# A change to a kernel

A Trainium2 kernel in raw Bass. Each change is traced through the code before it is run; then its result is given, and at the end why.

## The inputs

From the reference program:

~~~python
D_MODEL = 1024
BATCH = 1
SEQ = 512
DEPTH = 1
DEC_BATCH = 1
DEC_SEQ = 1024
PAST_LEN = 128
H_RET = 8
DK_RET = 64
DV_RET = 64
RET_CHUNK = 128
H_MLA = 4
MLA_Q_RANK = 256
MLA_KV_RANK = 128
MLA_NOPE = 128
MLA_ROPE = 64
MLA_V = 128
Q_BLOCK = 128
ROPE_BASE = 10000.0
D_MIX = H_RET * DV_RET + H_MLA * MLA_V
D_IN = 2 * H_RET * DK_RET + 2 * H_RET * DV_RET + MLA_Q_RANK + MLA_KV_RANK + MLA_ROPE
N_GROUPS = 4
EXPERTS_PER_GROUP = 8
N_EXPERTS = N_GROUPS * EXPERTS_PER_GROUP
TOP_K = 2
D_EXPERT = 512
MOE_BLOCK = 128
EPS = 1e-6
kernel_name = 'hymba_retnet_mla_hmoe_encoder'
_drawn_inputs = setup_inputs
def setup_inputs(seed: int = 0) -> dict:
    key = jax.random.key(seed)
    ks = jax.random.split(key, 20)
    f32 = jnp.float32
    nrm = lambda k, shape, scale: jax.random.normal(k, shape, f32) * scale
    base_decay = -(5.0 + jnp.arange(H_RET, dtype=f32)) * math.log(2.0)
    return {
        'x_prompt': nrm(ks[0], (BATCH, SEQ, D_MODEL), 1.0),
        'x_sample': nrm(ks[1], (DEC_BATCH, DEC_SEQ, D_MODEL), 1.0),
        'g_mix': 1.0 + nrm(ks[2], (DEPTH, D_MODEL), 0.01),
        'w_in': nrm(ks[3], (DEPTH, D_MODEL, D_IN), D_MODEL ** -0.5),
        'ret_log_decay': base_decay[None, None, :] + nrm(ks[4], (DEPTH, 2, H_RET), 0.1),
        'ret_gn_g': 1.0 + nrm(ks[5], (DEPTH, H_RET * DV_RET), 0.01),
        'mla_q_norm_g': 1.0 + nrm(ks[6], (DEPTH, MLA_Q_RANK), 0.01),
        'w_q_up': nrm(ks[7], (DEPTH, MLA_Q_RANK, H_MLA * (MLA_NOPE + MLA_ROPE)), MLA_Q_RANK ** -0.5),
        'mla_kv_norm_g': 1.0 + nrm(ks[8], (DEPTH, MLA_KV_RANK), 0.01),
        'w_kv_up': nrm(ks[9], (DEPTH, MLA_KV_RANK, H_MLA * (MLA_NOPE + MLA_V)), MLA_KV_RANK ** -0.5),
        'w_out': nrm(ks[10], (DEPTH, D_MIX, D_MODEL), D_MIX ** -0.5),
        'g_ffn': 1.0 + nrm(ks[11], (DEPTH, D_MODEL), 0.01),
        'w_router_group': nrm(ks[12], (DEPTH, D_MODEL, N_GROUPS), D_MODEL ** -0.5),
        'w_router_expert': nrm(ks[13], (DEPTH, D_MODEL, N_EXPERTS), D_MODEL ** -0.5),
        'w_exp_gate': nrm(ks[14], (DEPTH, N_EXPERTS, D_MODEL, D_EXPERT), D_MODEL ** -0.5),
        'w_exp_up': nrm(ks[15], (DEPTH, N_EXPERTS, D_MODEL, D_EXPERT), D_MODEL ** -0.5),
        'w_exp_down': nrm(ks[16], (DEPTH, N_EXPERTS, D_EXPERT, D_MODEL), D_EXPERT ** -0.5),
        'g_final': 1.0 + nrm(ks[17], (D_MODEL,), 0.01),
    }
def setup_inputs(seed=0):
    import zlib
    import numpy as np
    out = dict(_drawn_inputs(seed))
    spreads = {}
    factors = {'g_mix': 3.03,
     'ret_gn_g': 5.763,
     'mla_q_norm_g': 8.0,
     'mla_kv_norm_g': 7.256,
     'g_ffn': 3.097,
     'g_final': 5.744}
    for name, (base, spread) in spreads.items():
        noise = np.random.default_rng([zlib.crc32(name.encode()), seed]).standard_normal(out[name].shape)
        drawn = base * np.exp(spread * noise) if base else spread * noise
        out[name] = __import__('jax').numpy.asarray(drawn.astype(out[name].dtype))
    for name, factor in factors.items():
        out[name] = (out[name] * factor).astype(out[name].dtype)
    return out
~~~

## The kernel

This version passes the check below. Parts that the changes do not touch are left out, as marked.

~~~python
from contextlib import ExitStack
import numpy as np
import concourse.bass as bass
from concourse import mybir
F32 = mybir.dt.float32
F32R = mybir.dt.float32r
BF16 = mybir.dt.bfloat16
I32 = mybir.dt.int32
U32 = mybir.dt.uint32
ALU = mybir.AluOpType
ACT = mybir.ActivationFunctionType
AX = mybir.AxisListType
P = 128
D = 1024
KD = D // P
SEQS = ((0, 4), (4, 8))
TILES = 12
TOK = TILES * P
HR, DR = 8, 64
# ... lines 20 to 29 left out
        self.eng, self.sem, self.per, self.base, self.n = eng, sem, per, 0, 0
# ... lines 31 to 35 left out
        ins.then_inc(self.sem, 1)
        self.n += 1
    def settle(self):
        self.eng.wait_ge(self.sem, self.base + self.n)
    def chain(self, ins):
        self.done(ins)
        self.settle()
def pairs(eng, tiles, body):
    for half in (0, 1):
        body(0, half, False)
    with eng.Fori(1, tiles // 2 - 1) as r:
        for half in (0, 1):
            body(r, half, False)
    for half in (0, 1):
        body(tiles // 2 - 1, half, half == 1)
def settle_waits(eng, tick):
    eng.sem_inc(tick, 1)
def three_passes(pe, out, st_hi, st_lo, mv_hi, mv_lo, first, last):
    pe.matmul(out, st_hi, mv_hi, start=first, stop=False)
    pe.matmul(out, st_hi, mv_lo, start=False, stop=False)
    return pe.matmul(out, st_lo, mv_hi, start=False, stop=last)
def phase_sems(nc, ctx):
    sems = []
    def clear():
        nc.clear_and_free_semaphores(sems)
        nc.all_engine_barrier()
    ctx.callback(clear)
    return sems
# ... lines 64 to 70 stand in the diff
        sems = phase_sems(nc, ctx)
        def sem(name):
            return phase_sem(nc, sems, "a_" + name)
        N = TILES
        NST = 6
        HW = DR // 2
        w_hi, w_lo = sb("w_hi", [P, 3, KD, 512], F32R), sb("w_lo", [P, 3, KD, 512], F32R)
        x_sb = sb("x_sb", [P, 2, D])
        xT_hi, xT_lo = sb("xT_hi", [P, 2, D], F32R), sb("xT_lo", [P, 2, D], F32R)
        late = sb("late", [P, NST, 512])
        st = sb("st", [P, N, HR, DR])
        wqT = sb("wqT", [P, HR, P])
        dmat = sb("dmat", [P, 2, HR // 2, P])
        rope_sb = sb("rope_sb", [P, N, 2, DR])
        part1, part2 = sb("part1", [P, 512]), sb("part2", [P, 512])
        tok = sb("tok", [P, HR, 2, DR])
        kv = sb("kv", [P, 2, 1024])
        qd, qs = sb("qd", [P, HR, P]), sb("qs", [P, HR, P])
        c_tok, ct = sb("c_tok", [P, 512]), sb("ct", [P, 512])
        gn_row, gq_row, gkv_row = sb("gn_row", [P, RW]), sb("gq_row", [P, QRANK]), sb("gkv_row", [P, KVRANK])
        ident = sb("ident", [P, P])
        g_col, eps = sb("g_col", [P, KD]), sb("eps", [P, 1])
        index, rate, wk = sb("index", [P, 4]), sb("rate", [P, 2, HR]), sb("wk", [P, 2, HR])
        rate2, dec = sb("rate2", [P, HR]), sb("dec", [P, HR])
        ssq, root, rstd = sb("ssq", [P, N]), sb("root", [P, N]), sb("rstd", [P, N])
        cssq, croot, crs = sb("cssq", [P, 2]), sb("croot", [P, 2]), sb("crs", [P, 2])
        c_junk = [sb("c_junk0", [P, QRANK], BF16), sb("c_junk1", [P, KVRANK], BF16)]
        kr1, kr2 = sb("kr1", [P, DR]), sb("kr2", [P, DR])
        vm, var, ort, rs = (sb(n, [P, HR]) for n in ("vm", "var", "ort", "rs"))
        k_tok = tok[:].rearrange("p h a d -> p (h a d)")[:, 0:512]
        stage = [late[:, i] for i in range(NST)]
        gate = [late[:, i] for i in range(2)]
        sc = late[:, 2:4].rearrange("p a (b i) -> p a b i", b=HR // 2)
        o_sb, retT = late[:, 4], late[:, 5]
        early = qd[:].rearrange("p h i -> p (h i)")
        junk = early[:, 0:512].bitcast(BF16)
        dist = early[:, 512:768].rearrange("p (a i) -> p a i", a=2)
        dtmp = early[:, 768:896]
        spans = early[:, 896:1024]
        kw = qs[:].rearrange("p h (a d) -> p h a d", a=2)
        bank = [ctx.enter_context(nc.psum_tensor(f"a_p{i}", [P, 512], F32)) for i in range(8)]
        pK, pV, pX, pT, pS = bank[0:2], bank[2:4], bank[4:6], bank[6], bank[7]
        pQ, pG, pC, pO = bank[0], bank[1], bank[2], bank[3]
        V, K, Q, C, G = range(5)
        COLS = {Q: (0, RW), K: (RW, RW), V: (2 * RW, RW), G: (3 * RW, RW), C: (4 * RW, CW)}
        SLOT = {K: 0, V: 1, Q: 2, G: 0, C: 1}
        def piece(m):
            g, k = m // KD, m % KD
            c0, w = COLS[g]
            return k, slice(c0, c0 + w), w_hi[:, SLOT[g], k, 0:w], w_lo[:, SLOT[g], k, 0:w], stage[m % NST][:, 0:w]
        s_const, s_tabs, s_eps = sem("const"), sem("tabs"), sem("eps")
# ... lines 122 to 127 stand in the diff
        s_pk, s_turn, s_krot, s_kw, s_kt, s_ktev = (sem(n) for n in ("pk", "turn", "krot", "kw", "kt", "ktev"))
        s_own, s_ownev, s_scan, s_zero = sem("own"), sem("ownev"), sem("scan"), sem("zero")
        s_kvst = [sem("kvst0"), sem("kvst1")]
        s_rate, s_exps, s_lin, s_dm, s_wk = sem("rate"), sem("exps"), sem("lin"), sem("dm"), sem("wk")
        s_kv = [sem("kv0"), sem("kv1")]
        s_pq, s_qrot, s_qt, s_qd, s_qs = (sem(n) for n in ("pq", "qrot", "qt", "qd", "qs"))
        s_ps, s_sc, s_o, s_osq, s_var, s_ort, s_rs, s_nrm = (
            sem(n) for n in ("ps", "sc", "o", "osq", "var", "ort", "rs", "nrm"))
        s_ret, s_rt, s_rtev, s_rst = sem("ret"), sem("rt"), sem("rtev"), sem("rst")
        s_pc, s_csq, s_croot, s_cinv, s_crs, s_kr, s_krr, s_ctok, s_ct, s_ctev, s_cst = (
            sem(n) for n in ("pc", "csq", "croot", "cinv", "crs", "kr", "krr", "ctok", "ct", "ctev", "cst"))
        s_pg, s_gate, s_gate2 = sem("pg"), sem("gate"), sem("gate2")
        def last_of(t):
            return any(t == first + tiles - 1 for first, tiles in SEQS)
        def first_of(t):
            return any(t == first for first, _ in SEQS)
        scan_steps = []
        for first, tiles in SEQS:
            for t in range(first, first + tiles):
                if t > first and not last_of(t):
                    scan_steps.append((t, slice(0, DR), t, t + 1))
                if last_of(t):
                    scan_steps += [(t, slice(DR, P), i + 1, i) for i in range(t - 2, first - 1, -1)]
        TAIL = sum(1 for step in scan_steps if step[0] == N - 1)
        def states_ready(t):
            seq_end = next(first + tiles for first, tiles in SEQS if t < first + tiles)
            return 2 * sum(1 for step in scan_steps if step[0] < seq_end)
        block = ctx.enter_context(nc.Block())
        @block.sync
        def _(sp):
            w_v = w_in.rearrange("(p k) n -> p k n", k=KD)
# ... lines 159 to 166 stand in the diff
                    sp.wait_ge(s_wlo, m - NST + 1)
                sp.dma_start(raw, w_v[:, k, cols]).then_inc(s_raw[m % NST], 16)
            def keep_kv(t):
                sp.wait_ge(s_ktev, t + 1)
                sp.wait_ge(s_vc, t + 1)
                sp.dma_start(mid[t][:, 0:1024], kv[:, t % 2, :]).then_inc(s_kvst[t % 2], 16)
            def load_kv(t):
                sp.wait_ge(s_kvst[t % 2], 16 * N // 2)
                if t < 2:
                    sp.wait_ge(s_own, N - 1 + t)
# ... lines 177 to 182 stand in the diff
            for m in range(NST):
                load_w(m)
            load_x(1)
            for m in range(NST, 2 * KD):
                load_w(m)
            load_x(2)
            sp.dma_start(rope_sb[:].rearrange("p t a d -> p t (a d)"),
                         rope.rearrange("t p a d -> p t (a d)")).then_inc(s_const, 16)
            sp.dma_start(dist, dist_d).then_inc(s_tabs, 16)
            sp.dma_start(spans, span_d).then_inc(s_tabs, 16)
            sp.dma_start(index[:], index_d).then_inc(s_tabs, 16)
            sp.dma_start(rate[:].rearrange("p a h -> p (a h)"),
                         log_decay.rearrange("a h -> (a h)").partition_broadcast(P)).then_inc(s_tabs, 16)
            for a in range(2):
                sp.dma_start(rate2[a * DR:(a + 1) * DR, :], log_decay[a].partition_broadcast(DR)).then_inc(s_tabs, 16)
            sp.dma_start(gq_row[:], g_q.partition_broadcast(P)).then_inc(s_tabs, 16)
# ... lines 199 to 217 stand in the diff
            sp.wait_ge(s_cst, 16 * N)
        @block.gpsimd
        def _(pool):
            nc.gpsimd.memset(eps[:], EPS).then_inc(s_eps, 1)
            w_v = w_in.rearrange("(p k) n -> p k n", k=KD)
            for m in range(2 * KD, 5 * KD):
                k, cols, _, _, raw = piece(m)
# ... lines 225 to 230 stand in the diff
            def finish(t):
                pool.wait_ge(s_nrm, t + 1)
                pool.wait_ge(s_gate2, t + 1)
                nc.gpsimd.tensor_tensor(o_sb, o_sb, gate[t % 2], ALU.mult).then_inc(s_ret, 1)
            def keep(t):
                pool.wait_ge(s_rtev, t + 1)
                pool.dma_start(mixT[t][:, 0:RW], retT).then_inc(s_rst, 16)
            for t in range(N):
                if t >= 2:
                    keep(t - 2)
# ... lines 241 to 246 stand in the diff
            pool.wait_ge(s_rst, 16 * N)
        @block.tensor
        def _(pe):
            def transpose_x(n):
                pe.wait_ge(s_x[n % 2], 16 * (n // 2 + 1))
                if n:
                    pe.wait_ge(s_lo, 2 * n)
                for b in range(2):
                    for j in range(4):
                        k = 4 * b + j
                        ins = pe.transpose(pX[b][:, j * P:(j + 1) * P], x_sb[:, n % 2, k:D:KD], ident[:])
                    ins.then_inc(s_xt, 1)
            def project(g, n, out, ks):
                w = COLS[g][1]
                for k in ks:
                    if n == (0 if g in (V, K) else N):
                        pe.wait_ge(s_wlo, g * KD + k + 1)
                    rows = slice(k * P, (k + 1) * P)
                    ins = three_passes(pe, out[:, 0:w], xT_hi[:, n % 2, rows], xT_lo[:, n % 2, rows],
                                       w_hi[:, SLOT[g], k, 0:w], w_lo[:, SLOT[g], k, 0:w], k == 0, k == KD - 1)
                return ins
            def own_state(t):
                pe.wait_ge(s_krot, t + 1)
                if t:
                    pe.wait_ge(s_ktev, t)
                for j in range(4):
                    ins = pe.transpose(pT[:, j * P:(j + 1) * P], k_tok[:, j * P:(j + 1) * P], ident[:])
                ins.then_inc(s_kt, 1)
# ... lines 275 to 320 left out
                ins.then_inc(s_rt, 1)
            def turn_queries(t, r):
                if r == 0:
                    pe.wait_ge(s_qrot, t + 1)
                    if t >= 2:
                        pe.wait_ge(s_rtev, t - 1)
                    elif t == 1:
                        pe.wait_ge(s_ctev, 1)
                    else:
                        pe.wait_ge(s_ktev, N)
                else:
                    pe.wait_ge(s_qd, 2 * t + 1)
                for j in range(4):
                    h = 4 * r + j
                    ins = pe.transpose(pT[:, j * P:(j + 1) * P], tok[:, h].rearrange("p a d -> p (a d)"), ident[:])
                ins.then_inc(s_qt, 1)
            def turn_latent(t):
                pe.wait_ge(s_ctok, t + 1)
                pe.wait_ge(s_qd, 2 * t + 2)
                for j in range(4):
                    ins = pe.transpose(pT[:, j * P:(j + 1) * P], c_tok[:, j * P:(j + 1) * P], ident[:])
                ins.then_inc(s_ct, 1)
            low, high = range(KD // 2), range(KD // 2, KD)
            pe.wait_ge(s_const, 32)
            transpose_x(0)
            for t in range(N):
                pe.wait_ge(s_lo, 2 * (t + 1))
# ... lines 348 to 354 stand in the diff
                if t >= 2:
                    pe.wait_ge(s_krot, t - 1)
# ... lines 357 to 363 stand in the diff
                    pe.wait_ge(s_krot, N - 1)
                project(Q, n, pQ, range(KD)).then_inc(s_pq, 1)
                if t:
                    scores(t - 1, 0)
                else:
                    own_state(N - 1)
                if t >= 2:
                    turn(t - 2)
                if t:
                    pe.wait_ge(s_ctok, t)
                else:
                    pe.wait_ge(s_vev, N - 1)
                project(C, n, pC, low)
                if t:
                    scores(t - 1, 1)
                project(C, n, pC, high).then_inc(s_pc, 1)
# ... lines 380 to 388 stand in the diff
                else:
                    pe.wait_ge(s_krot, N)
                project(G, n, pG, low)
                if t + 1 < N:
                    turn_queries(t, 1)
                else:
                    scores(t, 0)
                project(G, n, pG, high).then_inc(s_pg, 1)
                if t + 1 == N:
                    scores(t, 1)
                turn_latent(t)
            turn(N - 2)
            outputs(N - 1)
            turn(N - 1)
        @block.scalar
        def _(act):
# ... lines 405 to 410 stand in the diff
                if m < 2 * KD:
                    act.wait_ge(s_raw[m % NST], 16 * (m // NST + 1))
                else:
                    act.wait_ge(s_raw2[m % NST], 16 * ((m - 2 * KD) // NST + 1))
                if m // KD == C:
                    act.wait_ge(s_pv, N)
                if m // KD == G:
                    act.wait_ge(s_pk, N)
                nc.scalar.activation(hi, raw, ACT.Copy, scale=g_col[:, k:k + 1]).then_inc(s_whi, 1)
            def square(t):
                act.wait_ge(s_x[t % 2], 16 * (t // 2 + 1))
                one = slice(t, t + 1)
                if t:
                    act.wait_ge(s_root, t)
                nc.scalar.activation(junk, x_sb[:, t % 2, :], ACT.Square, accum_out=ssq[:, one]).then_inc(s_sq, 1)
                act.wait_ge(s_sq, t + 1)
                nc.scalar.activation(root[:, one], ssq[:, one], ACT.Sqrt, bias=eps[:, 0:1],
                                     scale=1.0 / D).then_inc(s_root, 1)
            def take_values(t):
                act.wait_ge(s_pv, t + 1)
                act.wait_ge(s_rstd, t + 1)
                if t >= 2:
                    act.wait_ge(s_kvst[t % 2], 16 * (t // 2))
                    act.wait_ge(s_own, t - 1)
                nc.scalar.activation(kv[:, t % 2, 512:1024], pV[t % 2][:], ACT.Copy,
                                     scale=rstd[:, t:t + 1]).then_inc(s_vev, 1)
            def take_keys(t):
# ... lines 438 to 448 left out
            def tables():
# ... lines 450 to 453 left out
                for d in range(2):
                    nc.scalar.activation(wk[:, d, :], rate[:, d, :], ACT.Exp, scale=index[:, d:d + 1])
                nc.scalar.activation(dec[:], rate2[:], ACT.Exp, scale=-float(P))
                for h in range(HR):
                    ins = nc.scalar.activation(wqT[:, h, :], spans, ACT.Exp, scale=rate2[:, h:h + 1])
# ... lines 459 to 494 left out
                    act.wait_ge(s_wlo, 5 * KD)
                nc.scalar.activation(o_sb, pO[:], ACT.Square).then_inc(s_osq, 1)
            def root_out(t):
                act.wait_ge(s_var, t + 1)
                nc.scalar.activation(ort[:], var[:], ACT.Sqrt, bias=eps[:, 0:1], scale=1.0 / DR).then_inc(s_ort, 1)
            def take_gate(t):
                act.wait_ge(s_pg, t + 1)
                if t >= 2:
                    act.wait_ge(s_ret, t - 1)
                else:
                    act.wait_ge(s_wlo, 5 * KD)
                nc.scalar.activation(gate[t % 2], pG[:], ACT.Silu, scale=rstd[:, t:t + 1]).then_inc(s_gate, 1)
            def take_latent(t):
                act.wait_ge(s_ct, t + 1)
                if t:
                    act.wait_ge(s_cst, 16 * t)
                nc.scalar.copy(ct[:], pT[:]).then_inc(s_ctev, 1)
            act.wait_ge(s_const, 32)
            act.wait_ge(s_eps, 1)
            hi_of_x(0)
            for m in range(KD):
                split_w(m)
            square(0)
            for m in range(KD, KD + 4):
                split_w(m)
            hi_of_x(1)
            for m in range(KD + 4, 2 * KD):
                split_w(m)
# ... lines 523 to 530 stand in the diff
                elif t == 2:
                    decays()
                take_values(t)
                take_keys(t - 1)
                take_own(t - 1)
                if 3 <= t <= 10:
                    split_w(2 * KD + t - 3)
            for m in range(C * KD, (C + 1) * KD):
                split_w(m)
            for t in range(N):
                if t == 0:
                    take_keys(N - 1)
                    take_own(N - 1)
                    for m in range(G * KD, (G + 1) * KD):
                        split_w(m)
                if t >= 2:
                    take_turned(t - 2)
                latent_norm(t)
# ... lines 549 to 556 stand in the diff
                take_gate(t)
                take_latent(t)
            take_turned(N - 2)
            square_out(N - 1)
            root_out(N - 1)
            take_turned(N - 1)
        @block.vector
        def _(dve):
            def lo_of_x(n):
# ... lines 566 to 571 stand in the diff
                k, _, hi, lo, raw = piece(m)
                dve.wait_ge(s_whi, m + 1)
                nc.vector.scalar_tensor_tensor(out=lo, in0=raw, scalar=g_col[:, k:k + 1], in1=hi.bitcast(F32),
                                               op0=ALU.mult, op1=ALU.subtract).then_inc(s_wlo, 1)
            def invert(t):
                one = slice(t, t + 1)
                dve.wait_ge(s_root, t + 1)
                nc.vector.reciprocal(rstd[:, one], root[:, one]).then_inc(s_rstd, 1)
            def center(t):
                v3 = kv[:, t % 2, 512:1024].rearrange("p (h d) -> p h d", h=HR)
                dve.wait_ge(s_vev, t + 1)
                if t:
                    dve.wait_ge(s_vc, t)
                nc.vector.tensor_reduce(vm[:], v3, AX.X, ALU.add).then_inc(s_vm, 1)
                dve.wait_ge(s_vm, t + 1)
                nc.vector.scalar_tensor_tensor(out=v3, in0=vm[:].unsqueeze(2).broadcast_to([P, HR, DR]),
                                               scalar=-1.0 / DR, in1=v3, op0=ALU.mult, op1=ALU.add).then_inc(s_vc, 1)
            def rotate(n, src):
                t = n % N
                cos, sin = (rope_sb[:, t, a, :].unsqueeze(1).broadcast_to([P, HR, DR]) for a in range(2))
                x3, a3, b3 = (y.rearrange("p (h d) -> p h d", h=HR) for y in (src, part1[:], part2[:]))
                one = rstd[:, t:t + 1]
                dve.wait_ge(s_const, 48)
                dve.wait_ge(s_rstd, t + 1)
                nc.vector.scalar_tensor_tensor(out=a3, in0=x3, scalar=one, in1=cos, op0=ALU.mult, op1=ALU.mult)
                nc.vector.scalar_tensor_tensor(out=b3[:, :, 0:HW], in0=x3[:, :, HW:DR], scalar=one,
                                               in1=sin[:, :, 0:HW], op0=ALU.mult, op1=ALU.mult)
                nc.vector.scalar_tensor_tensor(out=b3[:, :, HW:DR], in0=x3[:, :, 0:HW], scalar=one,
# ... lines 600 to 605 left out
            def turn_keys(t):
                dve.wait_ge(s_pk, t + 1)
# ... lines 608 to 645 left out
            def decays():
                for h in range(HR):
                    if h:
                        dve.wait_ge(s_lin, 2 * h)
                    nc.vector.tensor_scalar(dtmp, dist[:, 0], rate[:, 0, h:h + 1], None, ALU.mult).then_inc(s_lin, 1)
                    dve.wait_ge(s_lin, 2 * h + 1)
                    nc.vector.scalar_tensor_tensor(out=dmat[:, h % 2, h // 2, :], in0=dist[:, 1],
# ... lines 653 to 715 left out
                dve.wait_ge(s_ort, t + 1)
                if t:
                    dve.wait_ge(s_nrm, t)
                nc.vector.reciprocal(rs[:], ort[:]).then_inc(s_rs, 1)
                dve.wait_ge(s_rs, t + 1)
                dve.wait_ge(s_var, t + 1)
                nc.vector.tensor_tensor(o_sb.rearrange("p (h d) -> p h d", h=HR),
                                        pO[:].rearrange("p (h d) -> p h d", h=HR),
                                        rs[:].unsqueeze(2).broadcast_to([P, HR, DR]), ALU.mult).then_inc(s_nrm, 1)
            dve.wait_ge(s_const, 32)
            lo_of_x(0)
            for m in range(KD):
                split_w(m)
            invert(0)
            for m in range(KD, KD + 4):
                split_w(m)
            lo_of_x(1)
            for m in range(KD + 4, 2 * KD):
                split_w(m)
            invert(1)
            center(0)
            for first, tiles in SEQS:
                nc.vector.memset(st[0:DR, first], 0.0)
                nc.vector.memset(st[DR:P, first + tiles - 1], 0.0).then_inc(s_zero, 1)
            dve.wait_ge(s_zero, 2)
            dve.wait_ge(s_tabs, 144)
            for t in range(1, N):
                turn_keys(t - 1)
# ... lines 744 to 751 stand in the diff
                center(t)
                scan(t - 1, 0)
                if 3 <= t <= 10:
                    split_w(2 * KD + t - 3)
            for m in range(C * KD, (C + 1) * KD):
                split_w(m)
            for t in range(N):
                if t == 0:
                    turn_keys(N - 1)
                    weigh_keys(N - 1)
                else:
                    decayed(t - 1, 0)
                turn_queries(t)
                if t:
                    decayed(t - 1, 1)
                else:
                    for m in range(G * KD, (G + 1) * KD):
                        split_w(m)
                latent(t)
# ... lines 771 to 778 stand in the diff
                if t < TAIL // 2:
                    scan(N - 1, t)
            decayed(N - 1, 0)
            decayed(N - 1, 1)
            spread(N - 1)
            normalise(N - 1)
W_QN, W_KT, W_VT, W_QR, W_CAT = 0, 1024, 1536, 2048, 2560
def phase_latent(nc, mid, w_cat, w_out, rope, ident_d, mixT, w_fold):
    SCALE = float(NOPE + ROPE) ** -0.5
    BLK = TILES // 4
    with ExitStack() as ctx:
        def sb(name, shape, dt=F32):
            return ctx.enter_context(nc.sbuf_tensor("c_" + name, shape, dt))
        sems = phase_sems(nc, ctx)
        def sem(name):
            return phase_sem(nc, sems, "c_" + name)
        ident = sb("ident", [P, P])
        angles = sb("angles", [P, TILES, 2, DR])
        work = sb("work", [P, 4096])
        w_hi, w_lo = sb("w_hi", [P, W_CAT], F32R), sb("w_lo", [P, W_CAT], F32R)
        key_hi, key_lo = sb("key_hi", [P, 2, TOK], F32R), sb("key_lo", [P, 2, TOK], F32R)
        v_hi, v_lo = sb("v_hi", [P, TILES, P], F32R), sb("v_lo", [P, TILES, P], F32R)
        q_hi, q_lo = sb("q_hi", [P, HM, TOK], F32R), sb("q_lo", [P, HM, TOK], F32R)
        qr = sb("qr", [P, HM, TOK], F32R)
        pT_hi, pT_lo = sb("pT_hi", [P, 4096], F32R), sb("pT_lo", [P, 4096], F32R)
        part1, part2 = sb("part1", [P, 2, HM, DR]), sb("part2", [P, 2, HM, DR])
        rot = sb("rot", [P, 2, 2, HM, 2 * DR])
        oT = sb("oT", [P, 2, 512])
# ... lines 807 to 841 left out
        def bank_free(u, i):
            for v in range(u - 1, -1, -1):
                if banks(u)[i] in banks(v):
                    return done[v] + banks(v).index(banks(u)[i]) + 1
# ... lines 846 to 848 left out
        def _(sp):
            sp.dma_start(w_raw, w_cat).then_inc(s_w, 16)
            for t in range(3):
                sp.dma_start(stage[t], mid[t][:, M_CT:M_CT + 512]).then_inc(s_ct[t], 16)
            sp.dma_start(ident[:], ident_d).then_inc(s_const, 16)
            sp.dma_start(angles[:].rearrange("p t a d -> p t (a d)"),
                         rope.rearrange("t p a d -> p t (a d)")).then_inc(s_const, 16)
            for t in range(3, TILES):
                sp.wait_ge(s_clo, t - 2)
                sp.dma_start(stage[t % 3], mid[t][:, M_CT:M_CT + 512]).then_inc(s_ct[t % 3], 16)
# ... lines 859 to 866 left out
            for g, (s, h, b) in enumerate(groups):
                sp.wait_ge(s_oev, g + 1)
                sp.dma_start(mixT.rearrange("t p (e i) -> e p t i", e=8)[4 + h][:, 4 * b:4 * b + 4, :],
# ... lines 870 to 1269 left out
def phase_mix(nc, mixT, x_all, w_out, w_fold, g_ffn, w_rg, w_re, ident_d, route_d, blocks_d, x_mid, h_rows, table,
              gates, blocks, n_pairs, s_tick, s_tock, raw, s_raw0, w_exp, shares):
    with ExitStack() as ctx:
# ... lines 1273 to 1275 left out
        def sem(name):
            return phase_sem(nc, sems, "d_" + name)
# ... lines 1278 to 1280 left out
        before, ones = route[:, 2 * NE:2 * NE + P], route[:, 2 * NE + P:]
        stage = sb("stage", [P, 3, D])
        w_hi, w_lo = sb("w_hi", [P, KD, D], F32R), sb("w_lo", [P, KD, D], F32R)
        w_r = sb("w_r", [P, KD, NG + NE])
        g_row = sb("g_row", [P, D])
        eps = sb("eps", [P, 1])
        mx, xr = sb("mx", [P, 2, D]), sb("xr", [P, 2, D])
        mT_hi, mT_lo = sb("mT_hi", [P, 2, D], F32R), sb("mT_lo", [P, 2, D], F32R)
        x2, h_sb, hT = sb("x2", [P, 2, D]), sb("h_sb", [P, 2, D]), sb("hT", [P, D])
        junk = sb("junk", [P, D], BF16)
# ... lines 1291 to 1317 left out
        s_mhi, s_mlo, s_po, s_x2, s_sq, s_root, s_rstd, s_h = (
# ... lines 1319 to 1326 left out
        def _(sp):
            sp.dma_start(ident[:], ident_d).then_inc(s_const, 16)
# ... lines 1329 to 1333 left out
            sp.dma_start(mx[:, 0, :], mixT[0]).then_inc(s_in[0], 16)
            sp.dma_start(xr[:, 0, :], x_all[0]).then_inc(s_xr[0], 16)
# ... lines 1336 to 1341 left out
            def tile(r, half, last):
                t = 2 * r + half
                if not last:
# ... lines 1345 to 1348 left out
                    sp.dma_start(mx[:, 1 - half, :], mixT[t + 1]).then_inc(s_in[1 - half], 16)
# ... lines 1350 to 1352 left out
                    sp.dma_start(xr[:, 1 - half, :], x_all[t + 1]).then_inc(s_xr[1 - half], 16)
# ... lines 1354 to 1357 left out
        def _(pool):
# ... lines 1359 to 1371 left out
            pool.dma_start(x_mid[TILES], x_all[0]).then_inc(s_spare, 16)
# ... lines 1373 to 1401 left out
        def _(pe):
# ... lines 1403 to 1420 left out
            def tile(r, half, last):
# ... lines 1422 to 1426 left out
                for b in range(2):
                    for j in range(4):
                        k = 4 * b + j
                        ins = pe.transpose(pt[:, k * P:(k + 1) * P], h_sb[:, half, k:D:KD], ident[:])
# ... lines 1431 to 1444 left out
        def _(act):
# ... lines 1446 to 1455 left out
            def tile(r, half, last):
# ... lines 1457 to 1459 left out
                nc.scalar.activation(junk[:], x2[:, half, :], ACT.Square, accum_out=ssq[:]).then_inc(s_sq, 1)
                act.wait_ge(s_sq, t + 1)
                nc.scalar.activation(root[:], ssq[:], ACT.Sqrt, bias=eps[:], scale=1.0 / D).then_inc(s_root, 1)
# ... lines 1463 to 1589 left out
def phase_experts(nc, w_exp, ident_d, h_rows, table, shares, blocks, n_pairs, s_tick, raw, s_raw, x_mid, g_final,
                  out):
    KF = FE // P
    with ExitStack() as ctx:
# ... lines 1594 to 1596 left out
        def sem(name):
            return phase_sem(nc, sems, "e_" + name)
# ... lines 1599 to 1602 left out
        xg = [sb(f"xg{i}", [P, D]) for i in range(2)]
        xT_hi, xT_lo = sb("xT_hi", [P, D], F32R), sb("xT_lo", [P, D], F32R)
        act_g, h_sb = sb("act_g", [P, FE]), sb("h_sb", [P, FE])
        hT_hi, hT_lo = sb("hT_hi", [P, FE], F32R), sb("hT_lo", [P, FE], F32R)
        y_sb = [sb(f"y_sb{i}", [P, D]) for i in range(2)]
        part = [sb(f"part{i}", [P, 1]) for i in range(2)]
        gate = [sb(f"gate{i}", [P, 1]) for i in range(2)]
        g_row, eps = sb("g_row", [P, D]), sb("eps", [P, 1])
        ssq, root, rstd = sb("ssq", [P, TILES]), sb("root", [P, TILES]), sb("rstd", [P, TILES])
        x_sum = [raw[:, t // 4, (t % 4) * D:(t % 4 + 1) * D] for t in range(TILES)]
        junk = act_g[:].bitcast(BF16)
        pg, pu = (ctx.enter_context(nc.psum_tensor(f"e_{n}", [P, 512], F32)) for n in ("pg", "pu"))
        px = ctx.enter_context(nc.psum_tensor("e_px", [P, 1024], F32))
        ph = ctx.enter_context(nc.psum_tensor("e_ph", [P, 512], F32))
        py = ctx.enter_context(nc.psum_tensor("e_py", [P, 1024], F32))
# ... lines 1618 to 1627 left out
        s_sq, s_root, s_rstd, s_out, s_kept = (sem(n) for n in ("sq", "root", "rstd", "out", "kept"))
# ... lines 1629 to 1639 left out
        def _(sp):
            sp.dma_start(ident[:], ident_d).then_inc(s_const, 16)
# ... lines 1642 to 1708 left out
        def _(pe):
            pe.wait_ge(s_const, 32)
            def transpose_rows(b, half):
                for j in range(4):
                    k = 4 * b + j
                    ins = pe.transpose(px[:, k * P:(k + 1) * P], xg[half][:, k:D:KD], ident[:])
# ... lines 1715 to 1718 left out
            def step(r, half):
                n = 2 * r + half
                pe.wait_ge(s_xlo, 2 * (n + 1))
                for m, (acc, done) in enumerate(((pg, s_gate), (pu, s_up))):
                    if m == 0:
                        pe.wait_ge(s_h, n)
                    for k in range(KD):
# ... lines 1726 to 1728 left out
                        ins = three_passes(pe, acc[:], xT_hi[:, rows], xT_lo[:, rows], w_hi[:, m, cols],
# ... lines 1730 to 1742 left out
                for k in range(KF):
                    if k % 2 == 0:
                        pe.wait_ge(s_wlo[4 + k // 2], n + 1)
                    for b in range(2):
                        rows, cols = slice(k * P, (k + 1) * P), slice(k * D + b * 512, k * D + (b + 1) * 512)
# ... lines 1748 to 1754 left out
        def _(act):
# ... lines 1756 to 1759 left out
            def rows_hi(n):
                for b in range(2):
                    act.wait_ge(s_xt, 2 * n + b + 1)
                    nc.scalar.copy(xT_hi[:, b * 512:(b + 1) * 512], px[:, b * 512:(b + 1) * 512]).then_inc(s_xhi, 1)
# ... lines 1764 to 1788 left out
            for t in range(TILES):
# ... lines 1790 to 1792 left out
                nc.scalar.activation(junk, x_sum[t], ACT.Square, accum_out=ssq[:, one]).then_inc(s_sq, 1)
                act.wait_ge(s_sq, t + 1)
                nc.scalar.activation(root[:, one], ssq[:, one], ACT.Sqrt, bias=eps[:],
                                     scale=1.0 / D).then_inc(s_root, 1)
        @block.vector
        def _(dve):
# ... lines 1799 to 1802 left out
            def rows_lo(n):
                for b in range(2):
                    cols = slice(b * 512, (b + 1) * 512)
                    dve.wait_ge(s_xhi, 2 * n + b + 1)
                    nc.vector.tensor_tensor(xT_lo[:, cols], px[:, cols], xT_hi[:, cols].bitcast(F32),
# ... lines 1808 to 1842 left out
def tables():
# ... lines 1844 to 1847 left out
    rope = np.stack([np.concatenate([cos, cos], 1), np.concatenate([-sin, sin], 1)], 1)
    j, i = np.arange(P)[:, None], np.arange(P)[None, :]
    n = np.arange(P)
    return {
        "rope": rope.reshape(TILES, P, 2, DR).astype(np.float32),
        "ident": np.eye(P, dtype=np.float32),
        "dist": np.stack([np.maximum(i - j, 0), np.maximum(j - i, 0)], 1).astype(np.float32),
        "index": np.stack([-(P - 1 - n), -n, -(n + 1), -(P - n)], 1).astype(np.float32),
        "spans": np.concatenate([np.broadcast_to(-(n + 1), (DR, P)), np.broadcast_to(-(P - n), (DR, P))],
                                0).astype(np.float32),
        "route": np.concatenate([np.broadcast_to(np.arange(NE), (P, NE)),
                                 np.broadcast_to(np.arange(NE) // EPG, (P, NE)),
                                 (j < i), np.ones((P, P))], 1).astype(np.float32),
        "blocks": np.concatenate([np.arange(NE), np.zeros(MORE + AHEAD), np.arange(NE) * ROWS,
                                  np.zeros(MORE + AHEAD)])[None, :].astype(np.int32),
    }
WEIGHTS = {"g_mix": "g_mix", "w_in": "w_in", "log_decay": "ret_log_decay", "gn_g": "ret_gn_g",
           "g_q": "mla_q_norm_g", "g_kv": "mla_kv_norm_g", "w_out": "w_out", "g_ffn": "g_ffn", "w_rg": "w_router_group", "w_re": "w_router_expert",
           "w_gate": "w_exp_gate", "w_up": "w_exp_up", "w_down": "w_exp_down"}
def latent_weights(w_q_up, w_kv_up):
    q = w_q_up.reshape(QRANK, HM, NOPE + ROPE)
    kv = w_kv_up.reshape(KVRANK, HM, NOPE + VD)
    return np.concatenate([q[:, :, :NOPE].transpose(2, 1, 0).reshape(NOPE, HM * QRANK),
                           kv[:, :, :NOPE].transpose(2, 1, 0).reshape(NOPE, HM * KVRANK),
                           kv[:, :, NOPE:].transpose(2, 1, 0).reshape(VD, HM * KVRANK),
                           q[:, :, NOPE:].reshape(2, P, HM * ROPE).transpose(1, 0, 2).reshape(P, 2 * HM * ROPE)], 1)
def build(nc, d, out):
# ... lines 1875 to 1880 stand in the diff
    h_rows = scratch("h_rows", (ROWS, D))
    shares = scratch("shares", (2 * ROWS, 1))
    table = scratch("table", (NE * ROWS, 2), I32)
# ... lines 1884 to 1890 stand in the diff
        n_pairs = ctx.enter_context(nc.sbuf_tensor("n_pairs", [1, 2], I32))
        raw = ctx.enter_context(nc.sbuf_tensor("raw", [P, 3, 4096], F32))
        s_raw = [ctx.enter_context(nc.semaphore(f"raw{j}")) for j in range(6)]
        w_exp = [d[n].rearrange("e (p k) n -> e p (k n)", p=P) for n in ("w_gate", "w_up", "w_down")]
        phase_mix(nc, mixT, d["x"], d["w_out"], w_fold, d["g_ffn"], d["w_rg"], d["w_re"], d["ident"], d["route"],
                  d["blocks"], x_mid, h_rows.rearrange("(t p) n -> t p n", p=P), table, gates, blocks, n_pairs,
                  s_tick, s_tock, raw, s_raw, w_exp, shares)
        phase_experts(nc, w_exp, d["ident"], h_rows, table, shares, blocks, n_pairs, s_tick, raw, s_raw, x_mid,
                      d["g_final"], out)
def kernel(**inputs):
    import concourse.bacc as _bacc
    from concourse.bass_utils import run_bass_kernel_spmd as _run
    nc = _bacc.Bacc("TRN2", target_bir_lowering=False, num_devices=1)
    x = np.concatenate([np.asarray(inputs["x_prompt"])[0], np.asarray(inputs["x_sample"])[0]], 0)
    arrays = {"x": x.reshape(TILES, P, D), "g_final": inputs["g_final"], **tables()}
    arrays.update({name: np.asarray(inputs[key])[0] for name, key in WEIGHTS.items()})
    arrays["w_cat"] = latent_weights(np.asarray(inputs["w_q_up"])[0], np.asarray(inputs["w_kv_up"])[0])
    arrays = {"in_" + name: np.ascontiguousarray(a) for name, a in arrays.items()}
    d = {name[3:]: nc.dram_tensor(name, a.shape, mybir.dt.from_np(a.dtype), kind="ExternalInput").ap()
         for name, a in arrays.items()}
    out = nc.dram_tensor("out", (TILES, P, D), F32, kind="ExternalOutput").ap()
    build(nc, d, out)
    r = _run(nc, [arrays], core_ids=[0])
    y = r.results[0]["out"].reshape(1, TILES * P, D)
    cut = SEQS[0][1] * P
    return y[:, :cut], y[:, cut:]
~~~

## The check

Each version is built for the chip and then run in the instruction-level simulator with its race detector on. The run must end, and the outputs must be finite and agree with the reference within bounds. A version can fail by a data race, a semaphore race, a deadlock, NaN or inf, wrong values, a read of memory that it has not written, or a refusal by the build. The simulator fills memory that was never written with NaN and refuses most reads of bytes that still belong to an earlier tile. The race detector takes semaphore waits and drains, with what follows from them, as order. Queue order serves between TensorE's matmuls and transposes, except in the row-tile case below; on another engine it does not order a compute instruction's write after an earlier compute instruction's read, whatever the distance. It also counts as data races, when nothing orders them, two engines on one PSUM bank and 32-partition quadrant, reads included; two matmuls from different row tiles of one tiling mode into one bank and quadrant; and two Pool instructions in which different Q7 cores both read or both write the same 16 partitions, the cores being counted from each operand's start partition. A wait on an engine's compute instruction covers its earlier compute instructions. Most reads of SBUF or PSUM bytes last written under another tensor's name are refused, padding included.

## Change 1, to the kernel above

~~~diff
--- before.py
+++ after.py
@@ -64,7 +64,7 @@
 def phase_sem(nc, sems, name):
     sems.append(nc.alloc_semaphore(name))
     return sems[-1]
-def phase_project(nc, x_all, w_in, g_mix, g_q, g_kv, rope, ident_d, log_decay, gn_g, dist_d, index_d, span_d, mid, mixT):
+def phase_project(nc, x_all, w_in, g_mix, g_q, g_kv, rope, ident_d, log_decay, gn_g, dist_d, index_d, span_d, mid, x_turned, mixT):
     with ExitStack() as ctx:
         def sb(name, shape, dt=F32):
             return ctx.enter_context(nc.sbuf_tensor("a_" + name, shape, dt))
@@ -122,6 +122,7 @@
         s_raw, s_raw2 = ([sem(f"{n}{i}") for i in range(NST)] for n in ("raw", "raw2_"))
         s_whi, s_wlo = sem("whi"), sem("wlo")
         s_x = [sem("x0"), sem("x1")]
+        s_xst, s_xl = ([sem(f"{n}{i}") for i in range(2)] for n in ("xst", "xl"))
         s_xt, s_hi, s_lo = sem("xt"), sem("hi"), sem("lo")
         s_sq, s_root, s_rstd = sem("sq"), sem("root"), sem("rstd")
         s_pv, s_vev, s_vm, s_vc = sem("pv"), sem("vev"), sem("vm"), sem("vc")
@@ -159,8 +160,8 @@
             def load_x(n):
                 if n >= 2:
                     sp.wait_ge(s_xt, 2 * (n - 1))
-                    sp.wait_ge(s_sq, min(n - 1, N))
-                sp.dma_start(x_sb[:, n % 2, :], x_all[n % N]).then_inc(s_x[n % 2], 16)
+                    sp.wait_ge(s_sq, n - 1)
+                sp.dma_start(x_sb[:, n % 2, :], x_all[n]).then_inc(s_x[n % 2], 16)
             def load_w(m):
                 k, cols, _, _, raw = piece(m)
                 if m >= NST:
@@ -177,6 +178,10 @@
                 else:
                     sp.wait_ge(s_o, t - 1)
                 sp.dma_start(kv[:, t % 2, :], mid[t][:, 0:1024]).then_inc(s_kv[t % 2], 16)
+            def keep_x(n):
+                sp.wait_ge(s_lo, 2 * (n + 1))
+                sp.dma_start(x_turned[n][:, 0, :], xT_hi[:, n % 2, :].bitcast(F32)).then_inc(s_xst[n % 2], 16)
+                sp.dma_start(x_turned[n][:, 1, :], xT_lo[:, n % 2, :].bitcast(F32)).then_inc(s_xst[n % 2], 16)
             load_x(0)
             sp.dma_start(ident[:], ident_d).then_inc(s_const, 16)
             sp.dma_start(g_col[:], g_mix.rearrange("(p k) -> p k", k=KD)).then_inc(s_const, 16)
@@ -199,19 +204,16 @@
             sp.dma_start(gkv_row[:], g_kv.partition_broadcast(P)).then_inc(s_tabs, 16)
             sp.dma_start(gn_row[:], gn_g.partition_broadcast(P)).then_inc(s_tabs, 16)
             for n in range(N):
-                if n:
+                if n and n + 2 < N:
                     load_x(n + 2)
+                keep_x(n)
                 if n:
                     keep_kv(n - 1)
             keep_kv(N - 1)
             load_kv(0)
             load_kv(1)
             for t in range(N):
-                if t + 2 < N:
-                    load_x(N + t + 2)
-                    if t:
-                        load_kv(t + 1)
-                elif t + 1 < N:
+                if t and t + 1 < N:
                     load_kv(t + 1)
                 sp.wait_ge(s_ctev, t + 1)
                 sp.dma_start(mid[t][:, M_CT:M_CT + 512], ct[:]).then_inc(s_cst, 16)
@@ -225,6 +227,16 @@
                 pool.wait_ge(s_wlo, m - NST + 1)
                 pool.dma_start(raw, w_v[:, k, cols]).then_inc(s_raw2[m % NST], 16)
             pool.wait_ge(s_tabs, 144)
+            def fetch_x(t):
+                pool.wait_ge(s_xst[t % 2], 32 * N // 2)
+                if t < 2:
+                    pool.wait_ge(s_pk, N - 1 + t)
+                else:
+                    pool.wait_ge(s_pg, t - 1)
+                pool.dma_start(xT_hi[:, t % 2, :], x_turned[t][:, 0, :]).then_inc(s_xl[t % 2], 16)
+                pool.dma_start(xT_lo[:, t % 2, :], x_turned[t][:, 1, :]).then_inc(s_xl[t % 2], 16)
+            fetch_x(0)
+            fetch_x(1)
             def gated(t):
                 pool.wait_ge(s_gate, t + 1)
                 nc.gpsimd.tensor_tensor(gate[t % 2], gate[t % 2], gn_row[:], ALU.mult).then_inc(s_gate2, 1)
@@ -241,6 +253,8 @@
                 if t >= 1:
                     finish(t - 1)
                 gated(t)
+                if t + 2 < N:
+                    fetch_x(t + 2)
             keep(N - 2)
             finish(N - 1)
             keep(N - 1)
@@ -348,7 +362,8 @@
                 if t >= 2:
                     pe.wait_ge(s_vev, t - 1)
                 project(V, t, pV[t % 2], low)
-                transpose_x(t + 1)
+                if t + 1 < N:
+                    transpose_x(t + 1)
                 project(V, t, pV[t % 2], high).then_inc(s_pv, 1)
                 if t:
                     own_state(t - 1)
@@ -357,7 +372,7 @@
                 project(K, t, pK[t % 2], range(KD)).then_inc(s_pk, 1)
             for t in range(N):
                 n = N + t
-                pe.wait_ge(s_lo, 2 * (n + 1))
+                pe.wait_ge(s_xl[t % 2], 32 * (t // 2 + 1))
                 if t:
                     pe.wait_ge(s_qrot, t)
                 else:
@@ -380,9 +395,7 @@
                 turn_queries(t, 0)
                 if t:
                     outputs(t - 1)
-                if t + 1 < N:
-                    transpose_x(n + 1)
-                else:
+                if t + 1 == N:
                     turn_queries(t, 1)
                 if t:
                     pe.wait_ge(s_gate, t)
@@ -405,6 +418,8 @@
             def hi_of_x(n):
                 for b in range(2):
                     act.wait_ge(s_xt, 2 * n + b + 1)
+                    if n >= 2:
+                        act.wait_ge(s_xst[n % 2], 32 * (n // 2))
                     nc.scalar.copy(xT_hi[:, n % 2, b * 512:(b + 1) * 512], pX[b][:]).then_inc(s_hi, 1)
             def split_w(m):
                 k, _, hi, _, raw = piece(m)
@@ -523,8 +538,8 @@
             square(1)
             take_values(0)
             for t in range(1, N):
-                hi_of_x(t + 1)
                 if t + 1 < N:
+                    hi_of_x(t + 1)
                     square(t + 1)
                 if t == 1:
                     tables()
@@ -549,8 +564,6 @@
                 take_queries(t, 0)
                 if t:
                     square_out(t - 1)
-                if t + 1 < N:
-                    hi_of_x(N + t + 1)
                 if t:
                     root_out(t - 1)
                 take_queries(t, 1)
@@ -566,6 +579,8 @@
                 for b in range(2):
                     cols = slice(b * 512, (b + 1) * 512)
                     dve.wait_ge(s_hi, 2 * n + b + 1)
+                    if n >= 2:
+                        dve.wait_ge(s_xst[n % 2], 32 * (n // 2))
                     nc.vector.tensor_tensor(xT_lo[:, n % 2, cols], pX[b][:], xT_hi[:, n % 2, cols].bitcast(F32),
                                             ALU.subtract).then_inc(s_lo, 1)
             def split_w(m):
@@ -744,8 +759,8 @@
                 if t == 1:
                     key_weights()
                 weigh_keys(t - 1)
-                lo_of_x(t + 1)
                 if t + 1 < N:
+                    lo_of_x(t + 1)
                     invert(t + 1)
                 if t == 2:
                     decays()
@@ -771,8 +786,6 @@
                 weigh_queries(t, 0)
                 if t:
                     spread(t - 1)
-                if t + 1 < N:
-                    lo_of_x(N + t + 1)
                 if t:
                     normalise(t - 1)
                 weigh_queries(t, 1)
@@ -1875,6 +1888,7 @@
     def scratch(name, shape, dt=F32):
         return nc.dram_tensor("s_" + name, shape, dt, kind="Internal").ap()
     mid = scratch("mid", (TILES, P, M_W))
+    x_turned = scratch("x_turned", (TILES, P, 2, D))
     mixT = scratch("mixT", (TILES, P, D))
     w_fold = scratch("w_fold", (HM, P, D))
     x_mid = scratch("x_mid", (TILES + 1, P, D))
@@ -1884,7 +1898,7 @@
     with ExitStack() as ctx:
         s_tick, s_tock = (ctx.enter_context(nc.semaphore(n)) for n in ("tick", "tock"))
         phase_project(nc, d["x"], d["w_in"], d["g_mix"], d["g_q"], d["g_kv"], d["rope"], d["ident"], d["log_decay"],
-                      d["gn_g"], d["dist"], d["index"], d["spans"], mid, mixT)
+                      d["gn_g"], d["dist"], d["index"], d["spans"], mid, x_turned, mixT)
         phase_latent(nc, mid, d["w_cat"], d["w_out"], d["rope"], d["ident"], mixT, w_fold)
         gates = ctx.enter_context(nc.sbuf_tensor("gates", [P, TILES, 2], F32))
         blocks = ctx.enter_context(nc.sbuf_tensor("blocks", [1, 2, NBLK], I32))
~~~

### Trace

1. Hunks in diff order.
 - Signature: `x_turned` is added to `phase_project`.
 - New semaphores `s_xst[2]` and `s_xl[2]`.
 - `load_x`: only n < N; the `s_sq` wait becomes n-1.
 - `keep_x(n)`: SP stores `xT_hi`/`xT_lo` slot n%2 to DRAM and increments `s_xst[n % 2]` by 16 twice.
 - SP loops: `load_x` is limited, `keep_x` is added, second-pass loads are removed.
 - Pool: `fetch_x(t)` loads slot t%2 of `xT_hi`/`xT_lo` back and increments `s_xl[t % 2]` by 16 twice. Calls 0 and 1 follow the weight loop and the `s_tabs` wait; the others follow `gated(t)`.
 - PE: `transpose_x` only below N; the second pass waits on `s_xl`; its transposes are removed.
 - ACT and DVE: waits on `s_xst` before rewriting a slot; second-pass `hi_of_x`/`lo_of_x` are removed.
 - `build`: DRAM scratch `x_turned` of (12, 128, 2, 1024) is passed in.

2. Are all x tiles still loaded? Tiles 0, 1 and 2 are loaded up front. The SP loop runs `load_x(n + 2)` for n = 1..9, giving 3..11. For n = 11 the load waits for `s_xt` 20 and `s_sq` 10. These are tiles 0..9 transposed and squared, so slot 1 is free of tile 9. PE performs `transpose_x(0)` and then t+1 = 1..11. ACT and DVE take tiles 0 and 1 before the loop and 2..11 in it. The counts agree.

3. Can a slot be rewritten while `keep_x` reads it? `keep_x(0)` waits `s_lo` 2 and adds 32 to `s_xst[0]`. For n = 2 ACT waits `s_xst[0]` 32; for n = 10 it waits 160, which is keeps 0, 2, 4, 6 and 8. `keep_x(10)` cannot begin until `s_lo` 22, so no early part of it can fill that count. The full counts are required, as the Trainium skill's DMA page warns that a lower count can pass early when two DMAs in flight share a semaphore. DVE has the same wait. PE readers of the old slot are covered by `transpose_x(n)`: its `s_xt` follows earlier PE work in order, and tile n-2's projections were issued before it (V and K of t = n-2 precede `transpose_x` in t = n-1). This closes.

4. Does SP stall in the first pass? At n = 2 SP runs `load_x(4)` (`s_xt` 6, `s_sq` 3), `keep_x(2)` (`s_lo` 6), `keep_kv(1)`. `keep_x(2)` is needed by `hi_of_x(4)`, at t = 3 on ACT. `keep_kv(0)`, ahead of it, needs key and value work of tile 0, which ACT issued at t = 1. No cycle there.

5. Are the new operands legal? `x_turned[n][:, 0, :]` is [128, 1024] fp32 against a [128, 1024] bitcast slot. The fetch has an fp32 source and a float32r destination. The Trainium skill's DMA page says a float32r destination always casts, and casts belong to GpSimd, which is the issuer. The stored values already came from float32r tiles. DRAM bytes are written for all 12 tiles before the fetches: `pool.wait_ge(s_xst[t % 2], 32 * N // 2)` is 192 = 6 × 32. This is complete.

6. Are fetched slots free? For t = 0, `s_pk` 11 covers K of tile 10, the last reader of slot 0. For t = 1, `s_pk` 12 covers tile 11. For t = 2, `s_pg` 1 covers G of tile 0, the last projection of that trip. For t = 11, `s_pg` 10 covers tile 9. PE waits `s_xl[t % 2]` at 32 for t = 0, 64 for t = 2 and 192 for t = 11; each next fetch starts only after the preceding use. No race.

7. When does Pool reach `fetch_x(0)`? It stands behind `for m in range(2 * KD, 5 * KD)`, m = 16..39, each with `pool.wait_ge(s_wlo, m - NST + 1)`. With NST = 6: m = 16 waits 11, m = 37 waits 32, m = 38 waits 33, m = 39 waits 34. Pool therefore needs 34 `s_wlo` increments before any fetch is issued.

8. Where do the increments come from? Printed, DVE `split_w` makes them, one per piece. Before the loop: m = 0..15, total 16. First pass t = 3..10: m = 16..23, total 24. Then the C group, m = 24..31, total 32. G is 4, so its group is m = 32..39, and DVE runs it in the second pass at t = 0:
 `turn_keys(N - 1)`, `weigh_keys(N - 1)`, then `turn_queries(t)`, and only after that, in the `else`, `for m in range(G * KD, (G + 1) * KD): split_w(m)`.
 So increments 33 and 34 lie behind DVE `turn_queries(0)`.

9. What does DVE `turn_queries(0)` need? Its body is among the lines left out. It is the rotation of the Q projection: PE signals `project(Q, n, pQ, range(KD)).then_inc(s_pq, 1)` and later waits `s_qrot` before transposing `tok`. A version ordered without races must have this rotation wait for `s_pq` 1 or for a later signal that covers that projection, as `turn_keys` visibly waits `s_pk`. Bank `pQ` gets its Q data from that projection alone.

10. What does that projection need now? PE at t = 0 of the second pass first executes `pe.wait_ge(s_xl[t % 2], 32 * (t // 2 + 1))`, i.e. `s_xl[0]` at 32. Only `fetch_x(0)` increments `s_xl[0]` this early, and it is queued on Pool behind the m = 38 and m = 39 waits. The removed line waited on `s_lo` 26, fed by ACT and DVE, and needed nothing behind Pool's m = 38 wait.

11. Is there a way out of the ring? Pool at m = 38 sees `s_wlo` = 32 and needs 33. DVE is in `turn_queries(0)` needing `s_pq` 1. PE is at `s_xl[0]` with value 0. ACT may go ahead: its `split_w(32)` is after `take_own(N - 1)`, yet ACT raises `s_whi`, not `s_wlo`. Moreover `own_state(N - 1)` on PE stands after the Q projection, so ACT is likely held at `take_keys(N - 1)` too. SP issues no fetches. Pool's waits run in program order on its sequencer, so nothing lets `fetch_x(0)` pass m = 38.

12. Remaining places: the SP second loop keeps `load_kv(t + 1)` for t = 1..10 as before. The late fetches after `gated(t)` would need `s_pg` t+1 for trip t, already met by `s_gate` t+1. They add no other ring, but they are never reached.

13. Weighing: the data ordering of the round trip holds. The ring Pool (`s_wlo` 33) → DVE (`s_pq` 1) → PE (`s_xl[0]` 32) → Pool is met on every schedule at the entry to the second pass. The only unseen link is the `s_pq` wait, or one that covers it, which the dataflow forces. The forecast is a hang with no earlier fault.

Verdict before the run: it deadlocks (chance of passing: 3 in 100).

### Result

The version deadlocked.

~~~text
DeadlockException: Deadlock detected!
simulate(): machine quiescent with 5 timeline(s) still parked — deadlock:
  Core 0: PE waits for PL, PL waits for DVE, DVE waits for PE.
  The program has branches, so an instruction said to be still to come may never run.
  Core 0: PE is stuck at I-1373 (EventSemaphore, just before kernel.py:54): a_xl0 (Sem123) is 0 and must be >= 32. PL I-309 (DMACopy, kernel.py:236) would add 16, but comes 3 instructions after I-303, where PL is stuck; 11 more instructions would add to it.
  Core 0: PL is stuck at I-303 (DMACopy, kernel.py:228): a_wlo (Sem118) is 32 and must be >= 33. DVE I-4257 (TensorScalarPtr, kernel.py:589) would add 1, but comes 6 instructions after I-4249, where DVE is stuck; 7 more instructions would add to it.
  Core 0: DVE is stuck at I-4249 (EventSemaphore, just before kernel.py:611): a_pq (Sem154) is 0 and must be >= 1. PE I-1404 (Matmult, kernel.py:56) would add 1, but comes 24 instructions after I-1373, where PE is stuck; 11 more instructions would add to it.
  Core 0: ACT is stuck at I-3349 (EventSemaphore, just before kernel.py:456): a_kt (Sem139) is 11 and must be >= 12. PE I-1410 (Matmult, kernel.py:287) would add 1, but comes 29 instructions after I-1373, where PE is stuck.
  Core 0: SP is stuck at I-192 (EventSemaphore, just before kernel.py:173): a_ktev (Sem140) is 11 and must be >= 12. ACT I-3350 (TensorCopy, kernel.py:456) would add 1, but comes 1 instruction after I-3349, where ACT is stuck.
~~~

## Trying a fix

Steps 7 to 11 found it. PE is at a_xl0 0 of 32, PL at a_wlo 32 of 33 for m = 38, DVE at a_pq 0 of 1. The first two fetches must precede Pool's m = 38 wait while keeping their own waits.

~~~diff
--- before.py
+++ after.py
@@ -223,19 +223,20 @@
             nc.gpsimd.memset(eps[:], EPS).then_inc(s_eps, 1)
             w_v = w_in.rearrange("(p k) n -> p k n", k=KD)
+            def fetch_x(t):
+                pool.wait_ge(s_xst[t % 2], 32 * N // 2)
+                if t < 2:
+                    pool.wait_ge(s_pk, N - 1 + t)
+                else:
+                    pool.wait_ge(s_pg, t - 1)
+                pool.dma_start(xT_hi[:, t % 2, :], x_turned[t][:, 0, :]).then_inc(s_xl[t % 2], 16)
+                pool.dma_start(xT_lo[:, t % 2, :], x_turned[t][:, 1, :]).then_inc(s_xl[t % 2], 16)
             for m in range(2 * KD, 5 * KD):
+                if m == G * KD + NST:
+                    fetch_x(0)
+                    fetch_x(1)
                 k, cols, _, _, raw = piece(m)
                 pool.wait_ge(s_wlo, m - NST + 1)
                 pool.dma_start(raw, w_v[:, k, cols]).then_inc(s_raw2[m % NST], 16)
             pool.wait_ge(s_tabs, 144)
-            def fetch_x(t):
-                pool.wait_ge(s_xst[t % 2], 32 * N // 2)
-                if t < 2:
-                    pool.wait_ge(s_pk, N - 1 + t)
-                else:
-                    pool.wait_ge(s_pg, t - 1)
-                pool.dma_start(xT_hi[:, t % 2, :], x_turned[t][:, 0, :]).then_inc(s_xl[t % 2], 16)
-                pool.dma_start(xT_lo[:, t % 2, :], x_turned[t][:, 1, :]).then_inc(s_xl[t % 2], 16)
-            fetch_x(0)
-            fetch_x(1)
             def gated(t):
                 pool.wait_ge(s_gate, t + 1)
~~~

Pool reaches m = 38 once a_wlo is 32, which the C group supplies. There the fetches need only `s_xst` 192 and `s_pk` 11 and 12, all products of the first pass, so PE can start Q and the ring opens. Pieces 38 and 39 follow, and no count changes. The main risk is a left-out line that relied on the removed second-pass `s_lo` or transpose order; a race hidden by the hang is possible but less likely than a pass. Chance of passing: 80 in 100.

The patched version passed the check.

The run confirms that the two earlier fetches open the ring and that no race or second hang hid behind it; the patched version was not run on a chip. The patch cures the fault with the same waits. The ring needed only `fetch_x(0)` ahead of the m = 38 wait; the forecast's "must" is too strict for `fetch_x(1)`, which PE first needs at t = 1 of the second pass. Pieces 38 and 39 now queue behind the waits of both fetches, but `s_wlo` 33 already came after `s_pk` 12, by the wait in ACT's `split_w(32)`, and after `fetch_x(0)`, by the Q projection. Only the wait on `s_xst[1]` is new to them. The forecast's feared left-out dependence on the removed second-pass order did not appear.

## Why change 1 failed

The rule comes from code and message: each queue meets its waits in program order, so an instruction cannot be issued past an earlier blocked wait.

In the passing kernel the same Pool loop stood, but PE's second pass began on `s_lo` 26, which DVE raised in `lo_of_x(12)` in the first pass. DVE reached that call behind pieces 16 to 23, which Pool loads, but nothing behind Pool's m = 38 wait was needed for it.

A chip would be harmed too: the Trainium skill's page on debugging hangs names unsatisfiable semaphore waits as a usual cause. No chip run is given.

The trace in hindsight. Steps 7 to 11 decided it, and their numbers hold. Two details beside them are wrong, though neither changes the outcome. Step 4 says ACT issued the value work of tile 0 at t = 1, but `take_values(0)` stands before that loop, and `s_vc` comes from DVE's `center(0)`, also before its loop. Step 5 says all 12 tiles are in DRAM before the fetches, but each fetch waits only for the six tiles of its own parity, which include the one it reads.

Step 9 rested on a left-out body, inferring the `s_pq` wait from dataflow; the message shows it. Step 11's likely guess that ACT is held is settled: `a_kt` is 11 of 12, awaiting `own_state(N - 1)` on PE. SP is stuck too, at `a_ktev` 11 of 12, a result of the ring and not a link in it.

The data ordering of the round trip, steps 3, 5 and 6, was not reached in full by the deadlocked run; the patched version, with the same `fetch_x` body and counts, passes the simulator.

To carry over. When a change makes a consumer wait on an instruction that is queued on an engine behind other waits, check that each of those waits can be met before that consumer runs. For a loop of throttled loads, compute the loop's last wait value and trace every increment up to it.
